# A change to a kernel

A Trainium2 kernel in raw Bass. Each change is traced through the code before it is run; then its result is given, and at the end why.

## The inputs

From the reference program:

~~~python
D_MODEL = 1024
BATCH = 1
SEQ = 512
DEPTH = 2
N_META = 16
N_A_LAYERS = DEPTH // 2
N_B_LAYERS = DEPTH - N_A_LAYERS
NORM_EPS = 1e-6
GDN_QK_HEADS = 8
GDN_V_HEADS = 16
GDN_DK = 128
GDN_DV = 128
GDN_CONV = 4
GDN_CHUNK = 64
GDN_QK_W = GDN_QK_HEADS * GDN_DK
GDN_V_W = GDN_V_HEADS * GDN_DV
GDN_CONV_W = 2 * GDN_QK_W + GDN_V_W
GDN_IN_W = GDN_CONV_W + GDN_V_W + 2 * GDN_V_HEADS
MLA_HEADS = 16
MLA_NOPE = 128
MLA_ROPE = 64
MLA_V = 128
MLA_Q_RANK = 256
MLA_KV_RANK = 128
MLA_QK = MLA_NOPE + MLA_ROPE
MLA_V_W = MLA_HEADS * MLA_V
MLA_IN_W = MLA_Q_RANK + MLA_V_W
ROPE_THETA = 10000.0
Q_BLOCK = 128
DEPTH_2 = 1
CTX_LEN = 256
GRID_W = 64
EPS = 1e-6
MIX_WIDTH = D_MODEL
GLA_WIDTH = MIX_WIDTH // 2
DIFF_WIDTH = MIX_WIDTH - GLA_WIDTH
GLA_HEADS = 4
GLA_DV = GLA_WIDTH // GLA_HEADS
GLA_DK = GLA_DV // 2
GLA_QK = GLA_HEADS * GLA_DK
GLA_GATE_RANK = 16
GLA_GATE_NORM = 16.0
GLA_CHUNK = 64
DIFF_HEADS = 4
DIFF_DV = DIFF_WIDTH // DIFF_HEADS
DIFF_DH = DIFF_DV // 2
def setup_inputs(seed=0):
    out = dict(first_inputs(seed))
    for name, value in second_inputs(seed + 1).items():
        if name != "x":
            out[name + "_2"] = value
    return out
def setup_inputs(seed=0):
    import zlib
    import numpy as np
    out = dict(_drawn_inputs(seed))
    spreads = {}
    factors = {'post_norm': 2.68,
     'gdn_out_norm': 2.867,
     'kv_norm': 4.585,
     'kv_latent_norm': 3.91,
     'mla_q_latent_norm': 8.0,
     'ctx_2': 2.813,
     'b_mod_2': 7.285,
     'norm1_g_2': 8.0,
     'gla_gate_up_2': 3.482,
     'gla_gate_bias_2': 8.0,
     'gla_norm_g_2': 8.0,
     'diff_q_norm_g_2': 8.0,
     'diff_k_norm_g_2': 8.0,
     'diff_lambda_q_2': 64.0,
     'diff_lambda_k_2': 8.0,
     'diff_norm_g_2': 64.0,
     'norm2_g_2': 8.0}
    for name, (base, spread) in spreads.items():
        noise = np.random.default_rng([zlib.crc32(name.encode()), seed]).standard_normal(out[name].shape)
        drawn = base * np.exp(spread * noise) if base else spread * noise
        out[name] = __import__('jax').numpy.asarray(drawn.astype(out[name].dtype))
    for name, factor in factors.items():
        out[name] = (out[name] * factor).astype(out[name].dtype)
    return out
~~~

## The kernel

This version passes the check below. Parts that the changes do not touch are left out, as marked.

~~~python
from contextlib import ExitStack
import concourse.bass as bass
import numpy as np
from concourse import mybir
F32 = mybir.dt.float32
ALU = mybir.AluOpType
ACT = mybir.ActivationFunctionType
AX = mybir.AxisListType
P = 128
D = 1024
KD = D // P
SEQ = 512
N_META = 16
L = SEQ + N_META
HALF = L // 2
C = 88
NCH = L // C
HC = NCH // 2
EPS = 1e-6
# ... lines 20 to 26 stand in the diff
CTX = 256
TOK2 = CTX + SEQ
FFN = 2816
KF = FFN // P
CH2 = 128
NCTX = CTX // CH2
NX = SEQ // CH2
SLOT = 2048
# ... lines 35 to 41 stand in the diff
        at += n
    return out, at
CONST, CONST_W = _layout()
def _tables():
    c = np.zeros((P, CONST_W), np.float32)
    def put(name, a):
        at, n = CONST[name]
        c[:a.shape[0], at:at + n] = a.reshape(a.shape[0], n)
    i = np.arange(C)
# ... lines 51 to 62 stand in the diff
    perm = np.zeros((P, P), np.float32)
    for m in range(P):
        perm[m + 16 if m % 32 < 16 else m - 16, m] = -1.0 if m % 32 < 16 else 1.0
    put("perm", perm)
    put("ones", np.ones((P, P), np.float32))
    put("mean_d", np.full((P, P), 1.0 / D, np.float32))
    put("mean_128", np.full((P, P), 1.0 / 128, np.float32))
    put("mean_256", np.full((P, P), 1.0 / 256, np.float32))
    put("mean_64", ((p[:, None] // 64 == p[None, :] // 64) / 64.0).astype(np.float32))
    inv = (np.float32(10000.0) ** (-np.arange(0, 64, 2, dtype=np.float32) / np.float32(64))).astype(np.float32)
    ang = (np.arange(L, dtype=np.float32)[:, None] * inv[None, :]).astype(np.float32)
    cos, sin = np.cos(ang).T, np.sin(ang).T
    put("ropeq", np.concatenate([cos, cos, -sin, sin]).astype(np.float32))
    put("pm", np.array([[1.0], [-1.0]], np.float32) * np.ones((1, P), np.float32))
    put("pick", (p[:, None] % 32 == np.arange(2)[None, :]).astype(np.float32))
    e = np.zeros((P, 4), np.float32)
    e[:, 0], e[:, 1], e[:, 2], e[:, 3] = EPS, 128 * EPS, 1.0, EPS * 2.0 ** -12
    put("eps", e)
# ... lines 81 to 83 left out
def _tables2():
    j = np.arange(CH2)[:, None]
    i = np.arange(CH2)[None, :]
    m = np.zeros((2, GLA_LV, CH2, CH2), np.float32)
# ... lines 88 to 94 left out
    inv = (np.float32(10000.0) ** (-np.arange(n, dtype=np.float32) / np.float32(n))).astype(np.float32)
    t = np.arange(SEQ)
    pos = np.stack([t // 64, t % 64]).astype(np.float32)
    ang = (pos[:, None, :] * inv[None, :, None]).astype(np.float32)
    ang = np.repeat(ang[:, None], 2, axis=1).reshape(64, SEQ)
    ang = np.concatenate([ang, ang])
    start = np.ones((P, TOK2), np.float32)
    start[:, ::CH2] = 0.0
    return np.concatenate([m, np.cos(ang), np.sin(ang), start], axis=1).astype(np.float32)
# ... lines 104 to 109 left out
    _at += _n
assert _at == P
GDN_SIDES = 240
# ... lines 113 to 124 stand in the diff
    "gla_r": ("ms0", 1), "lrl": ("rstd0", 1), "mo_t": ("go_t", 8),
}
CREDITED = ("og_d", "hid_d", "xo_d", "xo_tr", "ob_d", "out_st")
# ... lines 128 to 138 left out
def two_blocks(nc, t):
    ctx = ExitStack()
    with ctx:
# ... lines 142 to 145 left out
        CT = sb("CT", CONST_W)
        res = sb("res", KD * L)
# ... lines 148 to 154 left out
        scr = sb("scr", SCR_N)
        PS = ctx.enter_context(nc.psum_tensor("PS", [P, 8, 512], F32))
        def const(name, rows=P):
            at, n = CONST[name]
            return CT[0:rows, at:at + n]
        ident = const("ident")
# ... lines 161 to 178 left out
        one = const("eps")[:, 2:3]
# ... lines 180 to 207 left out
        R = [scr[:, a + k * 2 * L:a + (k + 1) * 2 * L] for k in range(8)]
        qkb = [x.rearrange("p (t n) -> p t n", t=2) for x in (R[0], res[:, 0:2 * L])]
        DT = R[1][0:C]
        kkm, kqm = R[2][0:C, 0:L], R[2][0:C, L:2 * L]
# ... lines 212 to 220 stand in the diff
        a += 18 * L + NCH * P
        oraw = scr[:, a:a + 2 * L]
        r2 = scr[:, a + 2 * L:a + 4 * L]
# ... lines 224 to 228 left out
        vkb = hn_all[0:C, KD * L + 1280:KD * L + 1536]
        hcb = [hn_all[0:C, KD * L + x:KD * L + x + 60].rearrange("p (k c h) -> p k c h", k=5, h=2) for x in (1536, 1620)]
        gl = hn_all[:, KD * L + 1600:KD * L + 1612]
# ... lines 232 to 256 stand in the diff
        def side_no(name, n):
            return SIDE.index((name, n)) + 1
        def side_bank(name, n):
# ... lines 260 to 262 left out
        names = """const_in vec_in x_in vec_tr vec_ev x_tr x_ev c_act sq0_done ms0 rstd0 hn0 ba_mm ba_ev gate_gc
            s0 s1 s2 wm_in side_mm side_ev conv silu sq_d r_d gincl_d dperm dsc dtr dnsq
            dmin_d dt_d qk_d kk oss dnr lam_e nprep attn_d gscan invA invB invP invT ks_d t_d w_d vn_d vk_d ds_d
            st_d o_d oe_d sqo_d sso r2_d og_d act_chain dve_chain act_g dve_g go0 go1 go2 go3 gout
# ... lines 267 to 270 left out
            sg_d fo0 fo1 fo_mm xo_d xo_tr ob_d out_st go_t csil_z rev rr km_d h_out h_in""".split()
        s = {n: sem(n) for n in names}
        s.update({n: s[old] for n, (old, _) in REUSED.items()})
        def up(name, n):
            return s[name], n + REUSED.get(name, (None, 0))[1] + (name in CREDITED)
# ... lines 276 to 283 left out
        act_link = dve_link = None
# ... lines 285 to 336 left out
        def gemm_out_dve(dve, n, gain, y, h, width):
# ... lines 338 to 354 left out
            for m in range(KD):
# ... lines 356 to 358 left out
                nc.vector.tensor_tensor(h[:, m, :], h[:, m, :], gtmp[:, m, 0:width], ALU.add).then_inc(s[n + "res"], 1)
# ... lines 360 to 446 left out
        def mla_pe(pe):
# ... lines 448 to 541 left out
            for n in range(MLA_HEADS):
                nxt = n + 1 < MLA_HEADS
# ... lines 544 to 577 left out
        def mla_act(act):
# ... lines 579 to 640 left out
            for n in range(MLA_HEADS):
                nxt = n + 1 < MLA_HEADS
# ... lines 643 to 853 left out
        def b2_pe(pe):
# ... lines 855 to 861 left out
            for k in range(KD):
                pe.wait_ge(*up("sq2_d", k + 1))
                ins = mm(PS[:, 0, :], const("mean_d"), sq2[:, k, CTX:TOK2], start=(k == 0), stop=(k == KD - 1))
            ins.then_inc(s["ms2"], 1)
            pe.wait_ge(*up("sq2_d", KD + 1))
# ... lines 867 to 890 left out
            mm(PS[:, 0, 0:1], const("pm", 2), lame, start=True, stop=True).then_inc(s["lam_mm"], 1)
# ... lines 892 to 901 left out
            for n, (x, _, w, _) in enumerate(tiles8):
# ... lines 903 to 905 left out
                mm(PS[:, 2 + n % 2, :], const("perm"), x[:, w - SEQ:w], start=True, stop=True).then_inc(s["dperm"], 1)
# ... lines 907 to 940 left out
            for z in range(2):
                for k in range(2):
# ... lines 943 to 946 left out
                    ins.then_inc(s["glog"], 1)
            for z in range(2):
                pe.wait_ge(*up("kdd_d", z + 1))
# ... lines 950 to 955 left out
                ins.then_inc(s["gktr"], 1)
                pe.wait_ge(*up("knat2_d", z + 1))
                order = (0, 1, 2, 3, 4) if z == 0 else (1, 0, 5, 4, 3)
                for n, c in enumerate(order):
                    for k in range(2):
                        i = 10 * z + 2 * n + k
                        if i >= 2:
                            pe.wait_ge(*up("snap_d", i - 1))
# ... lines 964 to 988 left out
            pe.wait_ge(*up("snap_d", 20))
# ... lines 990 to 1050 left out
        def b2_act(act):
# ... lines 1052 to 1054 left out
            for k in range(KD):
                act.wait_ge(*up("mres", k + 1))
                A(sq2[:, k, CTX:TOK2], hx[:, k, :], ACT.Square).then_inc(s["sq2_d"], 1)
# ... lines 1058 to 1062 left out
            A(sq2[:, :, 0:CTX], ctxT, ACT.Square).then_inc(s["sq2_d"], 1)
# ... lines 1064 to 1066 left out
            A(rs2, rs2, ACT.Exp, scale=-0.5).then_inc(s["rs2_d"], 1)
# ... lines 1068 to 1112 left out
            A(osq, PS[:, 0:4, :].rearrange("p b n -> p (b n)"), ACT.Sqrt, bias=const("eps")[:, 3:4], scale=2.0 ** -9).then_inc(s["osr"], 1)
            for n in range(4):
                act.wait_ge(*up("glog", n + 1))
# ... lines 1116 to 1121 left out
            for z in range(2):
                act.wait_ge(*up("gde", 2 * z + 1))
# ... lines 1124 to 1129 left out
                act.wait_ge(*up("gktr", z + 1))
# ... lines 1131 to 1166 left out
        def b2_dve(dve):
# ... lines 1168 to 1180 left out
            dve.wait_ge(*up("rs2_d", 1))
# ... lines 1182 to 1251 left out
            for z in range(2):
                e = P - 1 if z == 0 else 0
                cz = cum[:, z].rearrange("p k (c n) -> p k c n", n=P)
                if z == 1:
                    dve.wait_ge(*up("gktr", 1))
                TT(kdd.rearrange("p k (c n) -> p k c n", n=P), cz[:, :, :, e:e + 1].broadcast_to([P, 2, 6, P]), cz,
                   ALU.subtract).then_inc(s["gde"], 1)
                dve.wait_ge(*up("gdx", 3 * z + 1))
                TT(kdd, kdd, gk, ALU.mult).then_inc(s["kdd_d"], 1)
                dve.wait_ge(*up("gdx", 3 * z + 3))
                TT(qdec[:, z], qdec[:, z], gq, ALU.mult).then_inc(s["gde"], 1)
                order = (0, 1, 2, 3, 4) if z == 0 else (1, 0, 5, 4, 3)
                to = (None, 0, 1, 2, 3) if z == 0 else (None, 3, 2, 1, 0)
                for n, c in enumerate(order):
                    for k in range(2):
# ... lines 1267 to 1271 left out
                        else:
                            prev = snap[:, z, to[n - 1], k, :] if n > 1 else snap[:, z, 3 if z == 0 else 0, k, :]
                            dve.wait_ge(*up("snap_d", i - 1))
                            ins = V.scalar_tensor_tensor(out=o, in0=prev, scalar=gdec[:, z, k, c:c + 1],
                                                         in1=PS[:, 3 + k, 0:P], op0=ALU.mult, op1=ALU.add)
                        ins.then_inc(s["snap_d"], 1)
            def levels(z):
                for l in range(7):
# ... lines 1280 to 1288 left out
                    TT(E[:, :, :, ki, :], ref, cx[:, :, :, ki, :], ALU.subtract).then_inc(s["gexp_in"], 1)
# ... lines 1290 to 1334 left out
        def _(sp):
            credit(sp, ["out_st"])
            sp.dma_start(CT[:, :], t["tables"]).then_inc(s["const_in"], 16)
# ... lines 1338 to 1376 left out
            sp.dma_start(spill, res[:, :]).then_inc(s["h_out"], 16)
# ... lines 1378 to 1400 left out
            sp.wait_ge(*up("h_out", 16))
            sp.wait_ge(*up("side_mm", SIDES))
            sp.dma_start(res[:, :], spill).then_inc(s["h_in"], 16)
# ... lines 1404 to 1406 left out
        def _(pe):
# ... lines 1408 to 1413 left out
            nc.tensor.transpose(PS[:, 0, P:2 * P], rows_b, ident).then_inc(s["vec_tr"], 1)
# ... lines 1415 to 1451 left out
            def dense(name, n, ks=range(KD)):
                b = HAB.index(name[-1])
                slot_, m, sem = {"q": (0, 0, "s0"), "k": (0, 1, "s0"), "v0": (1, 0, "s1"), "v1": (1, 1, "s1"),
                                 "z0": (2, 0, "s2"), "z1": (2, 1, "s2")}[name[:-1]]
                if ks[0] == 0:
                    if m == 0 and b == 0:
                        pe.wait_ge(*up(sem, (n + 1) * (32 if sem == "s0" else 16)))
                    begin(name, n)
                o = PS[:, side_bank(name, n), 0:HALF]
                for k in ks:
                    ins = mm(o, wslot(slot_, 256)[:, k, m * P:(m + 1) * P], hn[:, k, b * HALF:(b + 1) * HALF],
                             start=(k == 0), stop=(k == KD - 1))
                if ks[-1] == KD - 1:
                    ins.then_inc(s["side_mm"], 1)
# ... lines 1466 to 1471 left out
            def natural(name, n):
                b = begin(name, n)
                if name[0] == "v":
                    pe.wait_ge(*up("silu", 4 * n + 3 + int(name[1])))
                    src = act6[:, 2 + int(name[1]), :]
                else:
                    pe.wait_ge(*up("qk_d", n + 1))
                    src = qkb[n % 2][:, 1, :]
                for j in range(HC):
                    c = HC * HAB.index(name[-1]) + j
                    ins = nc.tensor.transpose(PS[0:C, b, j * P:(j + 1) * P], src[:, c * C:(c + 1) * C], ident)
                ins.then_inc(s["side_mm"], 1)
            def out_mean(name, n):
                b = begin(name, n)
                x = 2 * int(name[2]) + HAB.index(name[3])
                pe.wait_ge(*up("oe_d", 6 * n + 6))
# ... lines 1488 to 1497 left out
            def mod_columns(name, n):
                b = begin(name, n)
                pe.wait_ge(*up("side_ev", side_no("m2", n)))
                for m in range(6):
                    ins = mm(PS[:, b, 2 * m:2 * m + 2], modrow[:, m * P:(m + 1) * P], const("pick"), start=True, stop=True)
# ... lines 1503 to 1512 left out
            def products(w, n):
# ... lines 1514 to 1517 left out
                qk_ = qkb[n % 2]
                for c in range(NCH):
                    x = slice(c * C, (c + 1) * C)
                    ins = mm(PS[0:C, 4 + c // HC, (c % HC) * C:(c % HC + 1) * C], qk_[:, 1, x], qk_[:, 1 - w, x],
                             start=True, stop=True)
# ... lines 1523 to 1535 stand in the diff
                elif name == "mt":
                    mod_columns(name, n)
                elif name[0:2] == "ms":
                    out_mean(name, n)
                elif name[0] == "m":
                    modulate(name, n)
                elif name[1:-1] == "n" or name[2:-1] == "n":
                    natural(name, n)
# ... lines 1544 to 1581 stand in the diff
                    squares(0, n)
                for c in range(NCH):
                    x = slice(c * C, (c + 1) * C)
                    if c > 0:
                        pe.wait_ge(*up("st_d", i * 5 + c))
                        mm(PS[0:C, 0, 0:256], qk_[:, 1, x], Sst[c % 2], start=True, stop=True).then_inc(s["ks_d"], 1)
                    fill(4 * c)
                    if c > 0:
# ... lines 1590 to 1596 stand in the diff
                    if c < NCH - 1:
                        pe.wait_ge(*up("vk_d", i * 5 + c + 1))
                        mm(PS[:, 1, 0:256], knat[:, c * P:(c + 1) * P], vkb, start=True, stop=True)\
# ... lines 1600 to 1602 left out
                    if c >= 2:
                        pe.wait_ge(*up("oe_d", i * 6 + c - 1))
                    for h in range(2):
# ... lines 1606 to 1608 left out
                        ins = mm(o, vnb[c % 2][:, h * P:(h + 1) * P], mat(AT, 6 * h + c), start=(c == 0), stop=True)
                    ins.then_inc(s["o_d"], 1)
                    fill(4 * c + 3)
                    if n < QK_HEADS:
# ... lines 1613 to 1616 left out
                if n < QK_HEADS:
                    level0(n)
            for name in ("qa", "qb", "ka", "kb", "v0a", "g0a", "g0b", "v0b", "g1a", "g1b"):
                item(name, 0)
            squares(0, 0)
            squares(1, 0)
            item("v1a", 0)
            item("v1b", 0)
# ... lines 1625 to 1627 left out
            for i in range(QK_HEADS):
# ... lines 1629 to 1632 left out
            pe.wait_ge(*up("oe_d", 6 * QK_HEADS))
# ... lines 1634 to 1637 left out
        def _(act):
# ... lines 1639 to 1683 left out
            def raw(name, n):
                c = ("q", "k", "v0", "v1").index(name[:-1])
                b = half(name)
                src = ready(name, n)
                if n > 0 or c >= 2:
                    act.wait_ge(*up("conv", n * 4 + c - 1))
                    act.wait_ge(*up("silu", n * 4 + c - 1))
                tile = (n, n + 8, n * 2 + 16, n * 2 + 17)[c]
                A(acc[c % 2][:, b * HALF:(b + 1) * HALF], src, ACT.Copy, scale=CONV[:, 3, tile:tile + 1])
                A(pre[c % 2][:, 3 + b * HALF:3 + (b + 1) * HALF], src, ACT.Copy).then_inc(s["side_ev"], 1)
            def silu(c, n):
                act.wait_ge(*up("conv", n * 4 + c + 1))
# ... lines 1696 to 1701 left out
            def zgate(name, n):
                src = ready(name, n)
                if name == "z0a":
                    act.wait_ge(*up("og_d", n))
                b = half(name)
                A(act6[:, 4 + int(name[1]), b * HALF:(b + 1) * HALF], src, ACT.Silu).then_inc(s["side_ev"], 1)
# ... lines 1708 to 1723 left out
            def natural(name, n):
                ready(name, n)
                at = HC * P * half(name)
                o = knat[:, at:at + HC * P] if name[0] == "k" else vnat[:, 6 * P * int(name[1]) + at:6 * P * int(name[1]) + at + HC * P]
                A(o, PS[0:C, side_bank(name, n), 0:HC * P], ACT.Copy).then_inc(s["side_ev"], 1)
# ... lines 1729 to 1732 left out
            def out_rstd(n):
                act.wait_ge(*up("side_ev", side_no("ms1b", n)))
                A(r2, r2, ACT.Exp, scale=-0.5).then_inc(s["r2_d"], 1)
            def mod_row(name, n):
                ready(name, n)
                j = int(name[1])
                A(modrow[:, 256 * j:256 * j + 256], PS[:, side_bank(name, n), 0:256], ACT.Copy).then_inc(s["side_ev"], 1)
            def mod_cols(n):
                ready("mt", n)
                A(mod[:, n * 12:n * 12 + 12], PS[:, side_bank("mt", n), 0:12], ACT.Copy).then_inc(s["side_ev"], 1)
            def output(c, i):
                act.wait_ge(*up("o_d", i * 6 + c + 1))
                if c == 0:
                    act.wait_ge(*up("og_d", i))
                src = PS[:, 2 + c % 2, 0:2 * C].rearrange("p (h n) -> p h n", h=2)
                x = slice(c * C, (c + 1) * C)
                A(oraw.rearrange("p (h n) -> p h n", h=2)[:, :, x], src, ACT.Copy)
                A(osqs.rearrange("p (h n) -> p h n", h=2)[:, :, x], src, ACT.Square).then_inc(s["oe_d"], 1)
# ... lines 1751 to 1811 stand in the diff
            silu(0, 0)
            raw("v0a", 0)
            decay("g0a", 0)
            decay("g0b", 0)
            silu(1, 0)
            square(0)
            raw("v0b", 0)
            decay("g1a", 0)
            decay("g1b", 0)
# ... lines 1821 to 1823 left out
            raw("v1a", 0)
            raw("v1b", 0)
# ... lines 1826 to 1828 left out
            for i in range(QK_HEADS):
                invert(i)
                scan(i)
            for name in OUT_MEANS:
                out_log(name, QK_HEADS - 1)
            out_rstd(QK_HEADS - 1)
# ... lines 1835 to 1838 left out
        def _(dve):
            nonlocal dve_link
            chain = Chain(dve, s["dve_chain"])
            dve_link = chain.link
# ... lines 1843 to 1856 left out
            dve_link(V.tensor_tensor(g3[1], ba[:, :, 16:32], dtb.rearrange("p (o h) -> p o h", o=1)
                                     .broadcast_to([C, NCH, 16]), ALU.add))
            dve_link(V.tensor_scalar(gx[2], gx[1], -1.0, None, ALU.mult))
            V.tensor_tensor(gx[2], gx[2], gx[1], ALU.min).then_inc(s["dve_g"], 1)
            dve.wait_ge(*up("act_g", 3))
            dve_link(V.tensor_scalar(gx[0], gx[0], 1.0, None, ALU.add))
            dve_link(V.reciprocal(GV[:, K_BETA * 96:K_BETA * 96 + 96], gx[0]))
            dve_link(V.scalar_tensor_tensor(out=gx[1], in0=gx[1], scalar=0.0, in1=gx[3], op0=ALU.max, op1=ALU.add))
            dve_link(V.tensor_scalar(gx[1], gx[1], -1.0, None, ALU.mult))
            V.tensor_tensor(GVk[:, K_G], g3[1], nega.rearrange("p (o h) -> p o h", o=1).broadcast_to([C, NCH, 16]),
# ... lines 1867 to 1869 left out
            V.tensor_tensor(gx[5], PS[0:C, 1, 0:96], GV[:, 0:96], ALU.subtract).then_inc(s["dve_g"], 1)
            dve.wait_ge(*up("act_g", 6))
            dve_link(V.tensor_tensor(GV[:, K_KD * 96:K_KD * 96 + 96], gx[5], GV[:, K_BETA * 96:K_BETA * 96 + 96],
# ... lines 1873 to 1875 left out
            dve_link(ins)
            def convolve(c, n):
                tile = (n, n + 8, n * 2 + 16, n * 2 + 17)[c]
                dve.wait_ge(*up("side_ev", side_no(("qb", "kb", "v0b", "v1b")[c], n)))
                for j in range(3):
                    ins = V.scalar_tensor_tensor(out=acc[c % 2], in0=pre[c % 2][:, j:j + L], scalar=CONV[:, j, tile:tile + 1],
                                                 in1=acc[c % 2], op0=ALU.mult, op1=ALU.add)
                    if j < 2:
                        dve_link(ins)
                    else:
# ... lines 1886 to 1896 stand in the diff
                V.tensor_tensor(gincl.rearrange("p (h c n) -> p h c n", h=2, n=C),
                                const("incl", C).rearrange("p (a b n) -> p a b n", a=1, b=1).broadcast_to([C, 2, NCH, C]),
                                hc[:, K_G].rearrange("p c (h o) -> p h c o", o=1).broadcast_to([C, 2, NCH, C]),
                                ALU.mult).then_inc(s["gincl_d"], 1)
            def exponent(h, n):
                for b in range(2):
                    name = "g%d%s" % (h, HAB[b])
                    dve.wait_ge(*up("side_ev", side_no(name, n)))
                    at = h * L + b * HALF
                    V.tensor_tensor(DT[:, at:at + HALF].rearrange("p (c n) -> p c n", n=C),
                                    PS[0:C, side_bank(name, n), 0:HALF].rearrange("p (c n) -> p c n", n=C),
                                    hcb[n % 2][:, K_GC, HC * b:HC * b + HC, h:h + 1].broadcast_to([C, HC, C]), ALU.subtract)\
                        .then_inc(s["dmin_d"], 1)
                if h == 1:
                    dve.wait_ge(*up("dmin_d", n * 5 + 4))
                    V.tensor_scalar(DT, DT, 0.0, None, ALU.min).then_inc(s["dmin_d"], 1)
            def normalise(n):
                dve.wait_ge(*up("r_d", n + 1))
                V.tensor_tensor(qkb[n % 2], act6[:, 0:2, :], h2(lrn), ALU.mult).then_inc(s["qk_d"], 1)
            def pair_mask(w, n):
                dve.wait_ge(*up("kk", 2 * n + w + 1))
                V.tensor_tensor(b3((kkm, kqm)[w]), PS[0:C, 4:6, 0:HALF].rearrange("p b (c n) -> p b c n", n=C),
                                const(("strict", "incl")[w], C).rearrange("p (a b n) -> p a b n", a=1, b=1)
                                .broadcast_to([C, 2, HC, C]), ALU.mult).then_inc(s["km_d"], 1)
            def pair_matrix(n):
                dve.wait_ge(*up("dt_d", n + 1))
                dve.wait_ge(*up("km_d", 2 * n + 1))
                dve_link(V.tensor_tensor(h2(NT), h2(DT), rep(kkm), ALU.mult))
# ... lines 1925 to 1949 stand in the diff
                    ins = V.tensor_tensor(egb[:, h, :], egbn[:, h, :], qkb[n % 2][:, 0, :], ALU.mult)
                dve.wait_ge(*up("km_d", 2 * n + 2))
                V.tensor_tensor(h2(AT), h2(DT), rep(kqm), ALU.mult).then_inc(s["attn_d"], 1)
            def out_scale(n):
                dve.wait_ge(*up("r2_d", n + 1))
                dve_link(V.scalar_tensor_tensor(out=oraw, in0=oraw, scalar=col("gdnout"), in1=r2, op0=ALU.mult,
                                                op1=ALU.mult))
            def out_gate(n):
                dve.wait_ge(*up("side_ev", side_no("z1b", n)))
                V.tensor_tensor(og[:, 2 * n:2 * n + 2, :], h2(oraw), act6[:, 4:6, :], ALU.mult).then_inc(s["og_d"], 1)
# ... lines 1960 to 1992 stand in the diff
                hc = hcb[i % 2]
                for c in range(NCH):
# ... lines 1995 to 2003 left out
                    for o, kind, done in ((vkb, K_KD, "vk_d"), (vnb[c % 2], K_BETA, "vn_d")):
                        if kind == K_KD and c == NCH - 1:
                            continue
                        V.tensor_tensor(h2(o), h2(PS[0:C, 0, 256:512]),
                                        hc[:, kind, c, :].rearrange("p (h o) -> p h o", o=1).broadcast_to([C, 2, P]),
                                        ALU.mult).then_inc(s[done], 1)
                    if c < NCH - 1:
# ... lines 2011 to 2013 left out
                        else:
                            dve.wait_ge(*up("st_d", i * 5 + c))
                            for h in range(2):
                                x = slice(h * P, (h + 1) * P)
# ... lines 2018 to 2021 left out
                    if nxt:
                        if c == 1:
                            normalise(n)
                        if c == 2:
                            convolve(2, n)
                        if c == 3:
                            pair_mask(0, n)
                            convolve(3, n)
                        if c == 4:
                            pair_mask(1, n)
# ... lines 2032 to 2037 stand in the diff
            exponent(0, 0)
            exponent(1, 0)
            normalise(0)
            convolve(2, 0)
            pair_mask(0, 0)
            pair_mask(1, 0)
# ... lines 2044 to 2049 stand in the diff
            out_scale(QK_HEADS - 1)
            out_gate(QK_HEADS - 1)
            gemm_out_dve(dve, "g", "post0", yT, hT, L)
# ... lines 2053 to 2060 left out
def kernel(**inputs):
# ... lines 2062 to 2065 left out
    arrays = {name: _np.ascontiguousarray(inputs[name]) for name in INPUTS}
# ... lines 2067 to 2073 left out
~~~

## The check

Each version is built for the chip and then run in the instruction-level simulator with its race detector on. The run must end, and the outputs must be finite and agree with the reference within bounds. A version can fail by a data race, a semaphore race, a deadlock, NaN or inf, wrong values, a read of memory that it has not written, or a refusal by the build. The simulator fills memory that was never written with NaN and refuses most reads of bytes that still belong to an earlier tile. The race detector takes semaphore waits and drains, with what follows from them, as order. Queue order serves between TensorE's matmuls and transposes, except in the row-tile case below; on another engine it does not order a compute instruction's write after an earlier compute instruction's read, whatever the distance. It also counts as data races, when nothing orders them, two engines on one PSUM bank and 32-partition quadrant, reads included; two matmuls from different row tiles of one tiling mode into one bank and quadrant; and two Pool instructions in which different Q7 cores both read or both write the same 16 partitions, the cores being counted from each operand's start partition. A wait on an engine's compute instruction covers its earlier compute instructions. Most reads of SBUF or PSUM bytes last written under another tensor's name are refused, padding included.

## Change 1, to the kernel above

~~~diff
--- before.py
+++ after.py
@@ -20,7 +20,9 @@
 QK_HEADS, V_HEADS = 8, 16
 GDN_Z = 4096
 GDN_BA = 6144
-LEVELS = 7
+LEVELS = 5
+B32 = 32
+MATS = 2 * NCH
 MLA_HEADS = 16
 MLA_QK = 192
 MLA_SCALE = MLA_QK ** -0.5
@@ -35,7 +37,7 @@
 SCR_N = 19880
 def _layout():
     at, out = 0, {}
-    for name, n in (("ident", P), ("incl", C), ("strict", C), ("level", LEVELS * C), ("level0t", C),
+    for name, n in (("ident", P), ("incl", C), ("strict", C), ("level", LEVELS * B32), ("level0t", B32), ("ident32", B32),
                     ("causal", P), ("fold", P), ("perm", P), ("ones", P), ("mean_d", P),
                     ("mean_128", P), ("mean_256", P), ("mean_64", P), ("ropeq", L), ("pm", P), ("eps", 4), ("pick", 2)):
         out[name] = (at, n)
@@ -51,12 +53,14 @@
     put("ident", np.eye(P, dtype=np.float32))
     put("incl", (i[:, None] <= i[None, :]).astype(np.float32))
     put("strict", (i[:, None] < i[None, :]).astype(np.float32))
-    lv = np.zeros((C, LEVELS, C), np.float32)
+    lv = np.zeros((C, LEVELS, B32), np.float32)
+    j = np.arange(B32)
     for l in range(LEVELS):
-        b = i >> l
-        lv[:, l] = (b[:, None] % 2 == 1) & (b[None, :] == b[:, None] - 1)
+        b = (i % B32) >> l
+        lv[:, l] = (b[:, None] % 2 == 1) & ((j >> l)[None, :] == b[:, None] - 1)
     put("level", lv)
-    put("level0t", np.ascontiguousarray(lv[:, 0].T))
+    put("level0t", ((j % 2 == 1)[None, :] & (j[None, :] == (i % B32)[:, None] + 1)).astype(np.float32))
+    put("ident32", (i[:, None] % B32 == j[None, :]).astype(np.float32))
     p = np.arange(P)
     put("causal", np.where(p[:, None] >= p[None, :], 0.0, -1e30).astype(np.float32))
     put("fold", (p[:, None] % 64 == p[None, :] % 64).astype(np.float32))
@@ -113,12 +117,12 @@
 REUSED = {
     "cx_tr": ("ks_d", 40), "ms2": ("w_d", 48), "ti": ("ds_d", 40), "lam_mm": ("o_d", 48), "dnms": ("sso", 0),
     "dpv": ("kk", 16),
-    "glog": ("invA", 168), "gktr": ("invB", 144), "sq2_d": ("oe_d", 48), "rs2_d": ("r2_d", 8),
+    "glog": ("invA", 56), "gktr": ("invB", 48), "sq2_d": ("oe_d", 48), "rs2_d": ("r2_d", 8),
     "xm_d": ("silu", 32), "te": ("r_d", 8), "dnln": ("dt_d", 8),
     "dex": ("side_ev", GDN_SIDES), "gzero": ("t_d", 40), "mt_d": ("vn_d", 48),
     "lam_s": ("vk_d", 40), "dnx": ("st_d", 40), "drope": ("sqo_d", 0), "dmx": ("sq_d", 8), "da": ("gincl_d", 8),
     "osq": ("dmin_d", 40), "oss_d": ("qk_d", 8), "dmerge": ("nprep", 8), "gabs": ("attn_d", 8),
- "gde": ("invP", 168), "kdd_d": ("invT", 168), "snap_d": ("conv", 32),
+ "gde": ("invP", 48), "kdd_d": ("invT", 96), "snap_d": ("conv", 32),
     "mo0": ("go0", 32), "mo1": ("go1", 32), "mo2": ("go2", 32), "mo3": ("go3", 32), "mout": ("gout", 8),
     "mout_ev": ("gout_ev", 8), "mo_sq": ("go_sq", 8), "mo_acc": ("go_acc", 8), "mo_ms": ("go_ms", 1),
     "mo_rstd": ("go_rstd", 1), "gla_o": ("sq0_done", 8), "gla_sq": ("x_ev", 5), "gla_ms": ("x_tr", 5),
@@ -212,9 +216,11 @@
         gincl = R[2][0:C]
         NT = R[3][0:C]
         AT = R[4][0:C]
-        TUb = [scr[0:C, a + 10 * L:a + 14 * L].rearrange("p (w n) -> p w n", w=2),
-               res[0:C, 2 * L:6 * L].rearrange("p (w n) -> p w n", w=2)]
-        Pm = R[7][0:C]
+        Ub = [R[5][0:C], res[0:C, 2 * L:4 * L]]
+        TUc = R[6][0:C, 0:2 * MATS * B32].rearrange("p (w n) -> p w n", w=2)
+        P6 = R[6][2 * B32:C, 0:MATS * 64]
+        T64 = res[0:64, 4 * L:4 * L + MATS * 64]
+        Pc = R[7][0:C, 0:MATS * B32]
         osqs = res[:, 6 * L:8 * L]
         egb = scr[:, a + 16 * L:a + 18 * L].rearrange("p (h n) -> p h n", h=2)
         knat = scr[0:C, a + 18 * L:a + 18 * L + NCH * P]
@@ -232,25 +238,36 @@
         vnb = [big[0:C, V_HEADS * L + 1536 + k * 256:V_HEADS * L + 1792 + k * 256] for k in range(2)]
         def mat(ap, m):
             return ap[:, m * C:(m + 1) * C]
+        ROWS = [slice(0, B32), slice(B32, 2 * B32), slice(2 * B32, C)]
+        def blk(ap, m, r, q):
+            return ap[r, m * C + q.start:m * C + q.stop]
+        def blks(ap, r, q):
+            return ap.rearrange("p (m n) -> p m n", m=MATS)[r, :, q]
         HAB = "ab"
         OUT_MEANS = ("ms0a", "ms0b", "ms1a", "ms1b")
-        SCAN_SIDE = ("v0a", "v0b", "v1a", "v1b", "z0a", "z0b", "z1a", "z1b")
-        L0BANK = (4, 5, 4)
+        SCAN_SIDE = ("v0b", "v1a", "v1b", "z0a", "z0b", "z1a", "z1b")
+        LAST_SIDE = ("z0b", "z1a", "z1b")
         def beside(i, l, part):
             own, following, out = {
-                (1, 0): ((), (), OUT_MEANS[0:2]), (1, 1): ((), ("qa",), OUT_MEANS[2:4]),
-                (2, 0): ((), ("qb",), ()), (2, 1): (("m0",), ("ka",), ()),
-                (3, 0): ((), ("kb",), ()), (3, 1): ((), ("g0a", "g0b"), ()),
-                (4, 0): (("m1",), ("g1a", "g1b"), ()), (4, 1): (("v0na", "v0nb", "v1na", "v1nb"), (), ()),
-                (5, 0): (("kna", "knb"), (), ()), (5, 1): (("m2",), (), ()),
-                (6, 0): ((), (), ()), (6, 1): (("mt",), (), ())}[l, part]
+                (1, 0): (("m0",), ("qa",), ()), (1, 1): ((), ("qb",), ()),
+                (2, 0): ((), ("ka",), ()), (2, 1): ((), ("kb",), ()),
+                (3, 0): (("m1",), (), OUT_MEANS), (3, 1): (("v0na", "v0nb"), ("g0a", "g0b"), ()),
+                (4, 0): (("v1na", "v1nb"), ("g1a", "g1b"), ()), (4, 1): (("kna", "knb"), (), ()),
+                (5, 0): ((), (), ()), (5, 1): ((), (), ()),
+                (6, 0): (("m2",), (), ()), (6, 1): (("mt",), (), ())}[l, part]
             return [(x, i - 1) for x in out if i > 0] + [(x, i + 1) for x in following if i + 1 < QK_HEADS] + \
                    [(x, i) for x in own]
+        def tail(i):
+            return ("v0a", i + 1) if i + 1 < QK_HEADS else ("z0a", i)
+        def scan_side(i):
+            if i + 1 == QK_HEADS:
+                return [(x, i) for x in LAST_SIDE]
+            return [(x, i if x[0] == "z" else i + 1) for x in SCAN_SIDE]
         SIDE = [(x, 0) for x in ("qa", "qb", "ka", "kb", "v0a", "g0a", "g0b", "v0b", "g1a", "g1b", "v1a", "v1b")]
         for i_ in range(QK_HEADS):
-            for l_ in range(1, LEVELS):
+            for l_ in range(1, 5):
                 SIDE += beside(i_, l_, 0) + beside(i_, l_, 1)
-            SIDE += [(x, i_ if x[0] == "z" else i_ + 1) for x in SCAN_SIDE if x[0] == "z" or i_ + 1 < QK_HEADS]
+            SIDE += [tail(i_)] + beside(i_, 6, 0) + beside(i_, 6, 1) + scan_side(i_)
         SIDE += [(x, QK_HEADS - 1) for x in OUT_MEANS]
         SIDES = len(SIDE)
         assert SIDES == GDN_SIDES, SIDES
@@ -1523,13 +1540,11 @@
                 ins.then_inc(s["kk"], 1)
             def level0(n):
                 pe.wait_ge(*up("nprep", n + 1))
-                for g in range(3):
-                    if g == 2:
-                        pe.wait_ge(*up("invP", n * 21 + 1))
-                    for m in range(4 * g, 4 * g + 4):
-                        ins = nc.tensor.transpose(PS[0:C, L0BANK[g], (m % 4) * C:(m % 4 + 1) * C], mat(NT, m),
-                                                  ident[0:C, 0:C])
-                    ins.then_inc(s["invA"], 1)
+                for m in range(MATS):
+                    for r in ROWS:
+                        ins = mm(PS[r, 4, m * B32:m * B32 + r.stop - r.start], blk(NT, m, r, r), ident[r, r], start=True,
+                                 stop=True)
+                ins.then_inc(s["invA"], 1)
             def item(name, n):
                 if name[0] == "g":
                     gates(name, n)
@@ -1544,38 +1559,69 @@
                 else:
                     dense(name, n)
             def invert(i):
-                TU = TUb[i % 2]
+                U = Ub[i % 2]
+                Tc = TUc[:, 0].rearrange("p (m n) -> p m n", m=MATS)
+                Uc = TUc[:, 1].rearrange("p (m n) -> p m n", m=MATS)
+                Pc_ = Pc.rearrange("p (m n) -> p m n", m=MATS)
+                T64_ = T64.rearrange("p (m n) -> p m n", m=MATS)
+                P6_ = P6.rearrange("p (m n) -> p m n", m=MATS)
                 for l in range(1, LEVELS):
-                    for g in range(3):
-                        pe.wait_ge(*up("invT", i * 21 + 3 * (l - 1) + g + 1))
-                        if l == 1 and g == 1 and i > 0:
-                            pe.wait_ge(*up("oe_d", 6 * i))
-                        for m in range(4 * g, 4 * g + 4):
-                            ins = mm(PS[0:C, 2 * g, (m % 4) * C:(m % 4 + 1) * C], mat(NT, m), mat(TU[:, 0], m),
-                                     start=True, stop=True)
-                        ins.then_inc(s["invA"], 1)
+                    pe.wait_ge(*up("invT", i * 12 + l))
+                    for m in range(MATS):
+                        for r in ROWS:
+                            ins = mm(PS[r, 0, m * B32:(m + 1) * B32], blk(NT, m, r, r), Tc[r, m, :], start=True, stop=True)
+                    ins.then_inc(s["invA"], 1)
                     for name, n in beside(i, l, 0):
                         item(name, n)
-                    for g in range(3):
-                        pe.wait_ge(*up("invP", i * 21 + 3 * l + g + 1))
-                        for m in range(4 * g, 4 * g + 4):
-                            x = slice((m % 4) * C, (m % 4 + 1) * C)
-                            if l < LEVELS - 1:
-                                mm(PS[0:C, 2 * g, x], mat(TU[:, 1], m), mat(Pm, m), start=True, stop=True)
-                            ins = mm(PS[0:C, 2 * g + 1, x], mat(Pm, m), mat(TU[:, 1], m), start=True, stop=True)
-                        ins.then_inc(s["invB"], 1)
+                    pe.wait_ge(*up("invP", i * 6 + l))
+                    if l == 1 and i > 0:
+                        pe.wait_ge(*up("oe_d", 6 * i))
+                    for m in range(MATS):
+                        x = slice(m * B32, (m + 1) * B32)
+                        for r in ROWS:
+                            mm(PS[r, 1, x], Uc[r, m, 0:r.stop - r.start], Pc_[r, m, :], start=True, stop=True)
+                        for r in ROWS:
+                            ins = mm(PS[r, 2, x], Pc_[r, m, 0:r.stop - r.start], Uc[r, m, :], start=True, stop=True)
+                    ins.then_inc(s["invB"], 1)
                     for name, n in beside(i, l, 1):
                         item(name, n)
+                a, b, c = ROWS
+                name, n = tail(i)
+                pe.wait_ge(*up("invT", i * 12 + 5))
+                for m in range(MATS):
+                    ins = mm(PS[b, 3, m * B32:(m + 1) * B32], blk(NT, m, a, b), T64_[a, m, a], start=True, stop=True)
+                ins.then_inc(s["invA"], 1)
+                dense(name, n, range(0, 3))
+                pe.wait_ge(*up("invT", i * 12 + 6))
+                pe.wait_ge(*up("invP", i * 6 + 5))
+                for m in range(MATS):
+                    x = slice(m * B32, (m + 1) * B32)
+                    mm(PS[b, 4, x], blk(U, m, b, b), Pc_[b, m, :], start=True, stop=True)
+                    ins = mm(PS[a, 5, x], Pc_[b, m, :], blk(U, m, b, b), start=True, stop=True)
+                ins.then_inc(s["invB"], 1)
+                dense(name, n, range(3, 6))
+                pe.wait_ge(*up("invT", i * 12 + 10))
+                for m in range(MATS):
+                    ins = mm(PS[c, m // 6, m % 6 * 64:m % 6 * 64 + 64], blk(NT, m, slice(0, 64), c), T64_[:, m, :],
+                             start=True, stop=True)
+                ins.then_inc(s["invA"], 1)
+                dense(name, n, range(6, 8))
+                for name, n in beside(i, 6, 0):
+                    item(name, n)
+                pe.wait_ge(*up("invP", i * 6 + 6))
+                for m in range(MATS):
+                    ins = mm(PS[0:64, 2, m * 24:(m + 1) * 24], P6_[:, m, :], blk(U, m, c, c), start=True, stop=True)
+                ins.then_inc(s["invB"], 1)
+                for name, n in beside(i, 6, 1):
+                    item(name, n)
             def scan(i):
                 n = i + 1
-                qk_, TU = qkb[i % 2], TUb[i % 2]
+                qk_, U = qkb[i % 2], Ub[i % 2]
+                todo = [(x, k) for x in scan_side(i) for k in range(KD)]
                 def fill(j):
-                    if n < QK_HEADS:
-                        dense(SCAN_SIDE[j // 3], i if SCAN_SIDE[j // 3][0] == "z" else n,
-                              (range(0, 3), range(3, 6), range(6, 8))[j % 3])
-                    elif j % 3 == 0:
-                        dense(SCAN_SIDE[4 + j // 6], i, range(4 * (j // 3 % 2), 4 * (j // 3 % 2) + 4))
-                pe.wait_ge(*up("invT", i * 21 + 21))
+                    for (name, of), k in todo[len(todo) * j // 24:len(todo) * (j + 1) // 24]:
+                        dense(name, of, range(k, k + 1))
+                pe.wait_ge(*up("invT", i * 12 + 12))
                 pe.wait_ge(*up("side_ev", side_no("knb", i)))
                 pe.wait_ge(*up("attn_d", i + 1))
                 if n < QK_HEADS:
@@ -1590,7 +1636,7 @@
                         pe.wait_ge(*up("t_d", i * 5 + c))
                     for h in range(2):
                         rhs = tbuf[:, h * P:(h + 1) * P] if c > 0 else vnat[:, h * 6 * P:h * 6 * P + P]
-                        ins = mm(PS[0:C, 0, 256 + h * P:256 + (h + 1) * P], mat(TU[:, 1], 6 * h + c), rhs, start=True,
+                        ins = mm(PS[0:C, 0, 256 + h * P:256 + (h + 1) * P], mat(U, 6 * h + c), rhs, start=True,
                                  stop=True)
                     ins.then_inc(s["w_d"], 1)
                     fill(4 * c + 1)
@@ -1751,61 +1797,66 @@
             def invert(i):
                 n = i + 1
                 nxt = n < QK_HEADS
+                if nxt:
+                    raw("qa", n)
+                mod_row("m0", i)
+                if nxt:
+                    raw("qb", n)
+                    raw("ka", n)
+                    raw("kb", n)
                 if i > 0:
                     for name in OUT_MEANS:
                         out_log(name, i - 1)
                     out_rstd(i - 1)
+                mod_row("m1", i)
                 if nxt:
-                    raw("qa", n)
-                    raw("qb", n)
-                    raw("ka", n)
-                mod_row("m0", i)
-                if nxt:
-                    raw("kb", n)
                     decay("g0a", n)
                     decay("g0b", n)
+                natural("v0na", i)
+                natural("v0nb", i)
+                if nxt:
                     decay("g1a", n)
                     decay("g1b", n)
-                mod_row("m1", i)
-                for name in ("v0na", "v0nb", "v1na", "v1nb"):
+                for name in ("v1na", "v1nb", "kna", "knb"):
                     natural(name, i)
                 if nxt:
                     pair_decay(n)
-                natural("kna", i)
-                natural("knb", i)
-                if nxt:
                     silu(0, n)
                     silu(1, n)
                     square(n)
+                    raw("v0a", n)
+                else:
+                    zgate("z0a", i)
                 mod_row("m2", i)
                 mod_cols(i)
             def scan(i):
                 n = i + 1
                 if n < QK_HEADS:
                     norm_log(0, n)
-                    raw("v0a", n)
+                    if i == 0:
+                        act.wait_ge(*up("h_out", 16))
                     output(0, i)
+                    raw("v0b", n)
                     norm_log(1, n)
                     norm_exp(n)
-                    raw("v0b", n)
+                    raw("v1a", n)
                     output(1, i)
-                    raw("v1a", n)
+                    raw("v1b", n)
                     output(2, i)
-                    raw("v1b", n)
                     silu(2, n)
                     zgate("z0a", i)
                     output(3, i)
                     zgate("z0b", i)
+                    output(4, i)
                     silu(3, n)
-                    output(4, i)
                     zgate("z1a", i)
                     output(5, i)
                     zgate("z1b", i)
                 else:
                     for c in range(NCH):
                         output(c, i)
-                        if c in (1, 2, 4, 5):
-                            zgate({1: "z0a", 2: "z0b", 4: "z1a", 5: "z1b"}[c], i)
+                        if c in (1, 3, 5):
+                            zgate({1: "z0b", 3: "z1a", 5: "z1b"}[c], i)
             act.wait_ge(*up("x_ev", 5))
             for name in ("qa", "qb", "ka", "kb"):
                 raw(name, 0)
@@ -1886,11 +1937,8 @@
                         ins.then_inc(s["conv"], 1)
             def b3(ap, n=2):
                 return ap.rearrange("p (b c n) -> p b c n", b=n, n=C)
-            def tile12(name):
-                return const(name, C).rearrange("p (o n) -> p o n", o=1).broadcast_to([C, 12, C])
             h2 = lambda ap: ap.rearrange("p (h n) -> p h n", h=2)
             rep = lambda ap: ap.rearrange("p (o n) -> p o n", o=1).broadcast_to([C, 2, L])
-            n12 = lambda ap: ap.rearrange("p (m n) -> p m n", n=C)
             def chunk_gates(n):
                 hc = hcb[n % 2]
                 dve_link(V.tensor_copy(hc[:, :, :, :], GVk[:, :, :, 2 * n:2 * n + 2]))
@@ -1925,25 +1973,25 @@
                 n4 = NT.rearrange("p (h c n) -> p h c n", h=2, n=C)
                 V.tensor_tensor(n4, n4, hcb[n % 2][:, K_BETA].rearrange("p c (h o) -> p h c o", o=1)
                                 .broadcast_to([C, 2, NCH, C]), ALU.mult).then_inc(s["nprep"], 1)
+            ident32 = const("ident32", C).rearrange("p (o n) -> p o n", o=1).broadcast_to([C, MATS, B32])
+            c12 = lambda ap: ap.rearrange("p (m n) -> p m n", n=B32)
             def start_inverse(n):
-                U = TUb[n % 2][:, 1]
-                dve.wait_ge(*up("nprep", n + 1))
-                dve_link(V.tensor_tensor(n12(U), n12(NT), tile12("level0t"), ALU.mult))
-                dve_link(V.tensor_tensor(n12(U), ident[0:C, 0:C].rearrange("p (o n) -> p o n", o=1)
-                                         .broadcast_to([C, 12, C]), n12(U), ALU.subtract))
-                for g in range(3):
-                    x = slice(4 * g * C, 4 * (g + 1) * C)
-                    pairs(n, 0, g)
-                    dve.wait_ge(*up("invP", n * 21 + g + 1))
-                    V.tensor_tensor(n12(TUb[n % 2][:, 0, x]), ident[0:C, 0:C].rearrange("p (o n) -> p o n", o=1)
-                                    .broadcast_to([C, 4, C]), n12(Pm[:, x]), ALU.subtract).then_inc(s["invT"], 1)
-            def pairs(n, l, g):
-                lev = const("level", C)[:, l * C:(l + 1) * C].rearrange("p (o n) -> p o n", o=1)\
-                    .broadcast_to([C, 4, C])
-                dve.wait_ge(*up("invA", n * 21 + 3 * l + g + 1))
-                V.tensor_tensor(n12(Pm[:, 4 * g * C:4 * (g + 1) * C]),
-                                n12(PS[0:C, L0BANK[g] if l == 0 else 2 * g, 0:4 * C]), lev, ALU.mult)\
-                    .then_inc(s["invP"], 1)
+                for r in ROWS:
+                    w = r.stop - r.start
+                    ins = V.tensor_tensor(c12(TUc[:, 1])[r, :, 0:w], blks(NT, r, r),
+                                          CT[r, CONST["level0t"][0]:CONST["level0t"][0] + w]
+                                          .rearrange("p (o n) -> p o n", o=1).broadcast_to([w, MATS, w]), ALU.mult)
+                dve_link(ins)
+                V.tensor_tensor(c12(TUc[:, 1]), ident32, c12(TUc[:, 1]), ALU.subtract)
+                dve.wait_ge(*up("invA", n * 7 + 1))
+                dve_link(V.tensor_tensor(c12(Pc), c12(PS[0:C, 4, 0:MATS * B32]), level(0), ALU.mult))
+                V.tensor_tensor(c12(TUc[:, 0]), ident32, c12(Pc), ALU.subtract).then_inc(s["invT"], 1)
+            def level(l):
+                return const("level", C)[:, l * B32:(l + 1) * B32].rearrange("p (o n) -> p o n", o=1)\
+                    .broadcast_to([C, MATS, B32])
+            def pairs(n, l):
+                dve.wait_ge(*up("invA", n * 7 + l + 1))
+                V.tensor_tensor(c12(Pc), c12(PS[0:C, 0, 0:MATS * B32]), level(l), ALU.mult).then_inc(s["invP"], 1)
             def output_decays(n):
                 dve_link(V.tensor_copy(gl, egbn.rearrange("p h (c n) -> p (h c) n", n=C)[:, :, C - 1]))
                 for h in range(2):
@@ -1960,33 +2008,48 @@
             def invert(i):
                 n = i + 1
                 nxt = n < QK_HEADS
-                TU = TUb[i % 2]
+                U = Ub[i % 2]
                 for l in range(1, LEVELS):
-                    for g in range(3):
-                        pairs(i, l, g)
+                    pairs(i, l)
                     if l == 1:
                         output_decays(i)
                         if nxt:
                             dve.wait_ge(*up("attn_d", i + 1))
                             chunk_gates(n)
-                    if l == 2 and i > 0:
-                        out_scale(i - 1)
-                    if l == 3 and i > 0:
-                        out_gate(i - 1)
-                    if l == 4 and nxt:
-                        exponent(1, n)
-                    for g in range(3):
-                        x = slice(4 * g * C, 4 * (g + 1) * C)
-                        w = slice(0 if l < LEVELS - 1 else 1, 2)
-                        dve.wait_ge(*up("invB", i * 18 + 3 * (l - 1) + g + 1))
-                        V.tensor_tensor(TU[:, w, x], TU[:, w, x], PS[0:C, 2 * g + w.start:2 * g + 2, 0:4 * C],
-                                        ALU.subtract).then_inc(s["invT"], 1)
+                    if l == 3 and nxt:
+                        convolve(1, n)
+                    dve.wait_ge(*up("invB", i * 6 + l))
+                    if l < LEVELS - 1:
+                        V.tensor_tensor(TUc, TUc, PS[0:C, 1:3, 0:MATS * B32], ALU.subtract).then_inc(s["invT"], 1)
                     if nxt:
                         if l == 2:
                             convolve(0, n)
                         if l == 3:
-                            convolve(1, n)
                             exponent(0, n)
+                a, b, c = ROWS
+                for w, r in ((0, a), (1, b), (0, b), (1, a), (1, c)):
+                    k = r.stop - r.start
+                    o = T64.rearrange("p (m n) -> p m n", m=MATS)[r, :, r] if w == 0 else blks(U, r, r)
+                    V.tensor_tensor(o, c12(TUc[:, w])[r, :, 0:k], c12(PS[0:C, 1 + w, 0:MATS * B32])[r, :, 0:k],
+                                    ALU.subtract).then_inc(s["invT"], 1)
+                dve.wait_ge(*up("invA", i * 7 + 6))
+                V.tensor_scalar(Pc[b, :], PS[b, 3, 0:MATS * B32], -1.0, None, ALU.mult).then_inc(s["invP"], 1)
+                if nxt:
+                    exponent(1, n)
+                dve.wait_ge(*up("invB", i * 6 + 5))
+                V.tensor_copy(T64.rearrange("p (m n) -> p m n", m=MATS)[b, :, a], c12(PS[b, 4, 0:MATS * B32]))\
+                    .then_inc(s["invT"], 1)
+                V.tensor_copy(blks(U, a, b), c12(PS[a, 5, 0:MATS * B32])).then_inc(s["invT"], 1)
+                if i > 0:
+                    out_scale(i - 1)
+                dve.wait_ge(*up("invA", i * 7 + 7))
+                V.tensor_scalar(P6.rearrange("p (b n) -> p b n", b=2), PS[c, 0:2, 0:MATS * B32], -1.0, None, ALU.mult)\
+                    .then_inc(s["invP"], 1)
+                if i > 0:
+                    out_gate(i - 1)
+                dve.wait_ge(*up("invB", i * 6 + 6))
+                V.tensor_copy(blks(U, slice(0, 64), c), PS[0:64, 2, 0:MATS * 24].rearrange("p (m n) -> p m n", m=MATS))\
+                    .then_inc(s["invT"], 1)
             def scan(i):
                 n = i + 1
                 nxt = n < QK_HEADS
@@ -2032,6 +2095,7 @@
                             pair_matrix(n)
                 if nxt:
                     start_inverse(n)
+            V.memset(Ub[0], 0.0)
             chunk_gates(0)
             convolve(0, 0)
             convolve(1, 0)
@@ -2044,6 +2108,9 @@
             pair_matrix(0)
             start_inverse(0)
             convolve(3, 0)
+            dve.wait_ge(*up("h_out", 16))
+            V.memset(T64, 0.0)
+            V.memset(Ub[1], 0.0)
             for i in range(QK_HEADS):
                 invert(i)
                 scan(i)
~~~

### Trace

1. The diff, hunk by hunk.
 - `LEVELS` becomes 5; `B32 = 32` and `MATS = 12` are new.
 - The `level` and `level0t` tables shrink to 32 columns per level, and `ident32` is new.
 - `REUSED` bases change for invA (56), invB (48), invP (48) and invT (96).
 - `TUb` and `Pm` give way to `Ub`, `TUc`, `P6`, `T64` and `Pc`, over R[5..7] and `res`.
 - `beside`, `tail`, `scan_side` and `SIDE` reorder the side items.
 - PE: `level0` uses bank 4 with 32-row blocks. `invert` uses banks 0 to 2, then merges in banks 3, 4, 5, then 0, 1, 2. `fill` is recut.
 - ACT: `invert` and `scan` are reordered, with a new `h_out` wait.
 - DVE: `start_inverse`, `pairs` and `invert` are rewritten. `exponent(1, n)` moves after the merge's first product. Memsets are added for `Ub[0]`, `T64` and `Ub[1]`.

2. Semaphore totals per head.
 - invA: 1 (`level0`) + 4 + 2 = 7, and 8·7 = 56.
 - invB: 4 + 2 = 6, giving 48.
 - invP: 4 + 2 = 6, giving 48.
 - invT: 1 at the start, 3 for l = 1..3, 5 diagonal blocks, 2 copies, 1 copy = 12, giving 96.
 - The PE waits `i * 12 + 5`, `+ 6`, `+ 10`, `+ 12` meet T64[a], U[b,b], T64[b,a] and the last U copy, as needed. All bases agree.

3. Side count.
 - The first list has 12 entries. Heads 0..6 each add 10 own + 8 following + 1 tail + 7 scan = 26, together 182. Head 7 adds 10 + 1 + 3 = 14. Out means add 7·4 + 4 = 32.
 - 12 + 182 + 14 + 32 = 240 = `GDN_SIDES`, so the assert holds.
 - ACT order against SIDE order for i = 0: qa, m0, qb, ka, kb, m1, g0a, g0b, v0na, v0nb, g1a, g1b, v1na, v1nb, kna, knb, v0a, m2, mt. ACT's `invert` consumes them in this order.

4. Are the new 32-row matmuls a row-tile conflict? In `PS[r, 0, ...]` row tile r feeds quadrant r, so three row tiles land in three quadrants. The merges put row tile a into quadrant b of bank 3, and row tile b into quadrant b of bank 4 and quadrant a of bank 5. One bank and quadrant is not fed by two 32-row tiles there. The later K = 64 and K = 24 products into banks 0 to 2 follow invT waits. That question closes.

5. First writes of the new buffers. `V.memset(Ub[0], 0.0)` precedes head 0. `T64` and `Ub[1]` are cleared after `dve.wait_ge(*up("h_out", 16))`, so the spill has read `res` first. `T64` spans 768 of the 1056 columns from 4L to 6L, clear of `osqs` at 6L. ACT's `act.wait_ge(*up("h_out", 16))` stands before the first `output`. These close.

6. Scan's banks 2 and 3 against the new invert. Bank 0 at l = 1 is written after invT `i * 12 + 1`, which comes from DVE at the end of the previous scan. Banks 1 and 2 are written after `oe_d 6 * i`, and bank 3 later still, so ACT's reads of banks 2 and 3 are done. This closes for i > 0.

7. Which banks hold side items? The body of `side_bank` is left out, but the old `invert` wrote `PS[0:C, 2 * g, ...]` and `2 * g + 1` for g = 0..2, that is banks 0 to 5, with side items issued between. A dense result is 264 fp32 columns and a bank holds 512 by the Trainium skill's PSUM page, so one bank cannot hold two. Banks 6 and 7 are the ones left for side items, apparently in alternation.

8. When is a gate item's bank free? `exponent` waits for `side_ev` of g, then reads `PS[0:C, side_bank(name, n), 0:HALF]` itself and increments `dmin_d`. So the bank is in use until DVE has run `exponent`, not only until ACT's `decay`. The body of `begin` is left out. In the old order g1a reused g0a's bank, and the item after g1b reused g1a's, where the invT and invP waits do not cover `exponent`. An explicit dependence on `dmin_d` is therefore implied in `begin`.

9. Gate pair 0, i = 0, n = 1. At (3,1) PE issues g0a, g0b, v0na, v0nb after invB of l = 3. DVE waits for that invB, updates `TUc`, then runs `exponent(0, n)`. v0na waits for it and it comes. Closed.

10. Gate pair 1, same head. `(4, 0): (("v1na", "v1nb"), ("g1a", "g1b"), ())` gives the PE order g1a, g1b, v1na, v1nb, issued between invA of l = 4 and the level's `ins.then_inc(s["invB"], 1)`.
 - v1na and v1nb take the two banks that g1a and g1b hold.
 - DVE at l = 4 runs `pairs(0, 4)`, then `dve.wait_ge(*up("invB", i * 6 + l))` = 4, then five subtracts, then `dve.wait_ge(*up("invA", i * 7 + 6))`, then the scalar op, and only then `exponent(1, n)`.
 - The removed lines `if l == 4 and nxt:` / `exponent(1, n)` stood before the invB wait; the new place is behind it.

11. Does another line break the circle? PE must get past v1na to issue invB 4. v1na needs the read of g1a's bank, and that read needs invB 4 and then invA 6, both later in PE's queue. ACT can finish `decay("g1a", 1)` and `decay("g1b", 1)`, but it does not run `exponent`. TensorE keeps matmuls in program order, and DVE is strict FIFO by the Trainium skill's TensorE page. So the circle stands: PE waits on `dmin_d`, DVE on invB. Head 0 has `nxt` true, so it arises on the first trip on every schedule.

12. If `begin` lacked the wait for these items, v1na would overwrite gates that DVE had not read, which is a data race. Since the old order already depended on that wait, the hang is the likelier form.

13. Remaining places. The tail order in PE (v0a in pieces 0–3, 3–6, 6–8, then m2, mt) matches SIDE. `convolve(1, n)` at l = 3 before invB needs kb from (2,1), already issued. These hold.

14. Forecast: the kernel stops in head 0, level 4. PE is held at v1na for a bank that DVE frees only after the invB that PE has still to issue. The left-out `begin` and `side_bank` leave a small doubt between hang and race.

Verdict before the run: it deadlocks (chance of passing: 7 in 100).

### Result

The version failed with a data race.

~~~text
RaceCondition: Single-core race (core 0)
READ(scr) without proper synchronization with prior op WRITE(scr) which is DVE instruction #44, but this READ is only synchronized with DVE instructions through #43.
Prior Instruction I-12856 : DVE TensorTensor wait:S[dve_chain]>=16 out=[dt.float32@scr_set+10566:[[19880, 88], [1, 1056]]] in=[dt.float32@scr_set+10566:[[19880, 88], [1, 1056]], dt.float32@hn_all_set+5784:[[6144, 88], [1, 2], [2, 6], [0, 88]]] op=AluOpType.mult  update:S[nprep]++1
Current Instruction I-12857 : DVE TensorTensor out=[dt.float32@scr_set+14118:[[19880, 32], [1, 384]]] in=[dt.float32@scr_set+10566:[[19880, 32], [88, 12], [1, 32]], dt.float32@CT_set+464:[[2214, 32], [0, 12], [1, 32]]] op=AluOpType.mult 
~~~

## Trying a fix

The current instruction reads `scr` from column 10566 in 32-column blocks with stride 88 and writes at 14118: the first product of `start_inverse`, `blks(NT, r, r)` into `TUc[:, 1]`. The prior one, DVE #44, is the beta product that writes `NT` and increments `nprep`. The change dropped `dve.wait_ge(*up("nprep", n + 1))`; the last DVE wait reaches only #43, and queue order does not cover this read. The repair has to supply that wait once, ahead of all three row products. A second slip is the circle of steps 10 and 11: `exponent(1, n)` stands behind `invB` of level 4, while v1na, issued before that increment, likely waits in `begin` for the gate's read. Its place before the `invB` wait must return, since its gate inputs are already issued.

~~~diff
--- before.py
+++ after.py
@@ -1977,4 +1977,5 @@
             c12 = lambda ap: ap.rearrange("p (m n) -> p m n", n=B32)
             def start_inverse(n):
+                dve.wait_ge(*up("nprep", n + 1))
                 for r in ROWS:
                     w = r.stop - r.start
@@ -2019,4 +2020,6 @@
                     if l == 3 and nxt:
                         convolve(1, n)
+                    if l == 4 and nxt:
+                        exponent(1, n)
                     dve.wait_ge(*up("invB", i * 6 + l))
                     if l < LEVELS - 1:
@@ -2035,6 +2038,4 @@
                 dve.wait_ge(*up("invA", i * 7 + 6))
                 V.tensor_scalar(Pc[b, :], PS[b, 3, 0:MATS * B32], -1.0, None, ALU.mult).then_inc(s["invP"], 1)
-                if nxt:
-                    exponent(1, n)
                 dve.wait_ge(*up("invB", i * 6 + 5))
                 V.tensor_copy(T64.rearrange("p (m n) -> p m n", m=MATS)[b, :, a], c12(PS[b, 4, 0:MATS * B32]))\
~~~

The `nprep` wait orders all three reads after #44, and the moved `exponent(1, n)` frees both gate banks before DVE waits for `invB` 4. No increment is added, so every base holds. The moved call needs only g1a and g1b, which PE issues earlier. Remaining risk: the 24-row blocks leave eight padding columns of `TUc[:, 1]` and of bank 4 unwritten, yet full-width operations read them; whether earlier phases filled them is not printed. Chance of passing: 60 in 100.

The patched version read memory that it had not written, or went out of bounds.

~~~text
RuntimeError: Attempt to read data for sbuf tensor scr (id: 15) accessed memory that's partially uninitialized
~~~

### A second try, on top of the first

The race is gone and a fault that it hid shows. The message names only `scr`; the columns follow from the code. In `start_inverse` the last of `ROWS` is 64 to 88, so its product writes `w` = 24 of every 32 columns of `TUc[:, 1]`. The next line, `V.tensor_tensor(c12(TUc[:, 1]), ident32, c12(TUc[:, 1]), ALU.subtract)`, reads all 32. Most of columns 24 to 31 of those rows have no write before it in head 0. A repair must fill them before the partial products: a zero per head also removes what `P6` leaves there. Widening the product would run past `NT` at the last matrix. `level0` has the same slip: it writes 24 of 32 columns of bank 4 in rows 64 to 88, and DVE reads 384. A 32-column slice of `ident` fills them with zeros.

~~~diff
--- before.py
+++ after.py
@@ -1543,6 +1543,6 @@
                 for m in range(MATS):
                     for r in ROWS:
-                        ins = mm(PS[r, 4, m * B32:m * B32 + r.stop - r.start], blk(NT, m, r, r), ident[r, r], start=True,
-                                 stop=True)
+                        ins = mm(PS[r, 4, m * B32:(m + 1) * B32], blk(NT, m, r, r), ident[r, r.start:r.start + B32],
+                                 start=True, stop=True)
                 ins.then_inc(s["invA"], 1)
             def item(name, n):
@@ -1978,4 +1978,5 @@
             def start_inverse(n):
                 dve.wait_ge(*up("nprep", n + 1))
+                dve_link(V.memset(TUc[ROWS[2], 1], 0.0))
                 for r in ROWS:
                     w = r.stop - r.start
~~~

The linked memset precedes the partial product, so the full-width subtraction reads zeros in the padding, and so do the level matmuls. In `level0`, columns 88 to 95 of `ident` are zero in rows 64 to 87, so the added outputs are zero. No indexed semaphore total moves; only the chain gains one link per head. The remaining risk is an order fault later in the rewritten inverse, or left-out bodies that count differently. Chance of passing: 73 in 100.

The patched version passed the check.

The last run confirms that the patched version passes; it was not run on a chip. It cures the missing wait and the unwritten padding. The padding columns feed only padding columns: the stationary slices, the final subtractions and the copies into `U` take 24 columns of the last block. So the memset and the `level0` hunk change no result that the kernel uses; the memset meets the check's rule on reads of unwritten memory. The `level0` hunk and the move of `exponent(1, n)`, which gives up the change's new place for that call, were not tested alone, and the move rests on a guess at `begin`. "already issued" is not exact: PE issues g1a and g1b after the `invA` increment of level 4, so DVE may have to wait for them.

## Why change 1 failed

The check's rule decides the first fault: waits and drains order accesses, and between two compute instructions queue order serves only for TensorE's matmuls and transposes, except in the row-tile case. Before the change the removed wait protected the same kind of read of `NT`. For the second fault the check refuses a read of memory never written. The old full-width product wrote all that the next line read.

The Trainium skill's VectorE page says the per-op DRAIN does not make a same-engine read-after-write safe. Its measured stale cases are a `[P,1]` operand and a tile's tail. This read starts at the first columns of a 1056-column write, so whether it would go stale on a chip is not settled.

The trace in hindsight. No step visited the first lines of `start_inverse`. Step 1 called them "rewritten", and step 2 counted increments without listing the removed waits. The deleted wait stands in the diff five lines below the context line that ends in `.then_inc(s["nprep"], 1)`; reading the two together shows the fault.

Step 5 closed "First writes of the new buffers" without `TUc`, and the second run showed unwritten bytes of `scr` being read. No step compared written with read widths for the 24-row block, in `TUc` or in bank 4. No run shows whether the bank 4 gap would have failed.

The deadlock of steps 10 and 11 would lie later, at level 4 of head 0, so step 14 misjudged what is met first. No run shows that deadlock. The patched version does not have that order, which fits the suspicion but does not prove it. Step 11's "on every schedule" went beyond the printed lines.

To carry over. When a DVE routine is rewritten, list each wait that the change removes. For each one, check whether any instruction of the new body still reads what an earlier instruction wrote with no other wait to cover it, since queue order on DVE does not cover a read after a write. Where a block is narrower than its slot, compare the columns written with the columns read.
